# A change to a kernel

A Trainium2 kernel in Tile for eight cores. Each change is traced through the code before it is run; then its result is given, and at the end why.

## The inputs

From the reference program:

~~~python
D_MODEL = 1024
BATCH = 1
SEQ = 512
DEPTH = 1
HEAD_DIM = 64
NSA_HEADS = D_MODEL // 2 // HEAD_DIM
NSA_KV_GROUPS = 2
CMP_BLOCK = 32
CMP_STRIDE = 16
CMP_HIDDEN = 256
SEL_BLOCK = 64
SEL_TOPN = 16
NSA_WINDOW = 512
SWA_HEADS = D_MODEL // 2 // HEAD_DIM
SWA_KV_HEADS = 2
SWA_WINDOW = 128
REL_BUCKETS = 32
REL_MAX_DIST = 128
MEM_LEN = 256
XATTN_HEADS = 4
XATTN_HEAD_DIM = D_MODEL // XATTN_HEADS
D_FF = ((8 * D_MODEL // 3 + 127) // 128) * 128
NSA_WIDTH = NSA_HEADS * HEAD_DIM
NSA_KV_WIDTH = NSA_KV_GROUPS * HEAD_DIM
SWA_WIDTH = SWA_HEADS * HEAD_DIM
SWA_KV_WIDTH = SWA_KV_HEADS * HEAD_DIM
IN_WIDTH = NSA_WIDTH + 6 * NSA_KV_WIDTH + 3 * NSA_HEADS + SWA_WIDTH + 2 * SWA_KV_WIDTH + 2 * D_MODEL
Q_BLOCK = 128
EPS = 1e-6
NEG_INF = -1e30
FORCE = 1e4
kernel_name = 'hybrid_nsa_swa_sink_macaron_layer'
~~~

The reference program's inputs, by name, type and shape, before any split over the cores:

~~~text
x: bfloat16 [1, 512, 1024]
mem: bfloat16 [1, 256, 1024]
norm_ffn1: bfloat16 [1, 1024]
w1_gate: bfloat16 [1, 1024, 2816]
w1_up: bfloat16 [1, 1024, 2816]
w1_down: bfloat16 [1, 2816, 1024]
norm_mix: bfloat16 [1, 1024]
w_in: bfloat16 [1, 1024, 4120]
cmp_pe_k: bfloat16 [1, 32, 64]
cmp_w1_k: bfloat16 [1, 2048, 256]
cmp_w2_k: bfloat16 [1, 256, 64]
cmp_pe_v: bfloat16 [1, 32, 64]
cmp_w1_v: bfloat16 [1, 2048, 256]
cmp_w2_v: bfloat16 [1, 256, 64]
attn_sinks: bfloat16 [1, 8]
rel_bias: bfloat16 [32, 16]
w_up_a: bfloat16 [1, 512, 1024]
w_up_b: bfloat16 [1, 512, 1024]
w_out: bfloat16 [1, 1024, 1024]
norm_xattn: bfloat16 [1, 1024]
norm_mem: bfloat16 [1, 1024]
w_xq: bfloat16 [1, 1024, 1024]
w_xkv: bfloat16 [1, 1024, 2048]
w_xo: bfloat16 [1, 1024, 1024]
norm_ffn2: bfloat16 [1, 1024]
w2_gate: bfloat16 [1, 1024, 2816]
w2_up: bfloat16 [1, 1024, 2816]
w2_down: bfloat16 [1, 2816, 1024]
norm_final: bfloat16 [1024]
~~~

## The kernel

This version passes the check below. Parts that the changes do not touch are left out, as marked.

~~~python
import math
from contextlib import ExitStack
import numpy as np
import ml_dtypes
import concourse.bass as bass
from concourse import mybir
BF = mybir.dt.bfloat16
F32 = mybir.dt.float32
H = mybir.dt.float16
ACT = mybir.ActivationFunctionType
ALU = mybir.AluOpType
AX = mybir.AxisListType
GROUPS = [list(range(8))]
ALL = ("core_a", "core_b", "hbm")
D = 1024
EPS = 1e-6
NEG = -1e30
TABW = 1024
FS = 64.0
def input_shard_spec():
    return {
        "w1_gate": (None, None, ALL),
# ... lines 23 to 32 left out
def _bucket(d):
    d = np.maximum(d, 0)
    dm = np.maximum(d, 1).astype(np.float32)
    large = 16 + (np.log(dm / np.float32(16)) / np.float32(math.log(8.0)) * 16).astype(np.int32)
    large = np.minimum(large, 31)
    return np.where(d < 16, d, large)
# ... lines 39 to 54 left out
        for half in range(2):
# ... lines 56 to 58 left out
    for half in range(2):
# ... lines 60 to 62 left out
def kernel(tc, ins, outs):
    nc = tc.nc
    V, A, PE, G, SP = nc.vector, nc.scalar, nc.tensor, nc.gpsimd, nc.sync
# ... lines 66 to 69 left out
    W = {k: v[0] for k, v in ins.items() if len(v.shape) == 3}
    pid = nc.sync.partition_id()
    pidg = nc.gpsimd.partition_id()
    with ExitStack() as es:
# ... lines 74 to 76 left out
        dr = es.enter_context(tc.tile_pool(name="dr", bufs=1, space=bass.MemoryType.DRAM))
        pp = es.enter_context(tc.psum_pool(name="pp", bufs=6))
        pt = es.enter_context(tc.psum_pool(name="pt", bufs=2))
        def S(name, shape, dt=BF, tag=None, bufs=1):
            return sb.tile(shape, dt, name=name, tag=tag or name, bufs=bufs)
        def PS(shape, dt=F32):
            return pp.tile(shape, dt, name="ps", tag="ps")
        def PT(shape, dt=BF):
            return pt.tile(shape, dt, name="pst", tag="pst")
        def preload(f):
            A.preload_act_table(f)
        def fmaj(k):
            return W[k].rearrange("(k p) n -> p k n", p=128)
# ... lines 90 to 94 left out
        A.dma_start(out=rows1[:], in_=ins["norm_ffn1"][0].rearrange("(k p) -> k p", p=128))
        A.dma_start(out=cst[:, 0:128], in_=cst_d[:, 0:128])
        ident, idrev, rep, sel = cst[:, 0:128], cst[:, 128:256], cst[0:64, 256:512], cst[:, 512:536]
        def ffn_w(i, tag):
            t = S(f"wf{i}", [128, 8704], tag=tag)
            return (t[:, 0:2816].rearrange("p (k n) -> p k n", k=8), t[:, 2816:5632].rearrange("p (k n) -> p k n", k=8),
                    t[:, 5632:8704].rearrange("p (k n) -> p k n", k=3))
        def gu_load(i, wg, wu, h, n=4):
            for wt, k in ((wg, f"w{i}_gate"), (wu, f"w{i}_up")):
                SP.dma_start(out=wt[:, n * h:n * h + n, :], in_=fmaj(k)[:, n * h:n * h + n, :])
        def down_load(i, wd):
            SP.dma_start(out=wd[:, 0:2, :], in_=W[f"w{i}_down"][0:256, :].rearrange("(k p) n -> p k n", p=128))
            SP.dma_start(out=wd[0:96, 2, :], in_=W[f"w{i}_down"][256:352, :])
# ... lines 108 to 150 left out
        def wgs_load(j):
            SP.dma_start(out=wGs[:, :, j, :],
                         in_=W["w_in"][:, 2072 + D * j:2072 + D * j + D].rearrange("(k p) (c n) -> c p k n", p=128, c=8)[bass.ds(pid, 1)].squeeze(0))
        SP.dma_start(out=wAB[:, 0:4, 0:512], in_=win[:, 0:4, 0:512])
        fence_d = dr.tile([1, 256], BF, name="fence_d")
        fence_h = dr.tile([1, 256], H, name="fence_h")
        nf = [0]
        def fence(ap):
            SP.dma_start(out=(fence_d if ap.dtype == BF else fence_h)[0:1, 8 * nf[0]:8 * nf[0] + 8], in_=ap)
            nf[0] += 1
# ... lines 161 to 169 left out
        idh = S("idh", [128, 128], H)
# ... lines 171 to 177 left out
        def warm(n):
            ps = PT([128, 512], F32)
            for _ in range(n):
                PE.matmul(ps[:, 0:384], ident, cst[:, 0:384], start=True, stop=True)
# ... lines 182 to 184 left out
        for _ in range(8):
            PE.matmul(psz[:], wz[:, 0:128], wz[:], start=True, stop=True)
        def gcol(n):
            return gF[:, {3: 0, 1: 8, 2: 16, 4: 24, 5: 32}[n]:][:, 0:8]
        def sumsq(tiles, ss, t0):
            for t, xx in enumerate(tiles):
                junk = S(f"jk{nf[0]}{t0}{t}", [128, D], tag=f"jk{t % 2}")
                if t % 2 == 0:
                    A.activation(junk[:], xx, ACT.Square, accum_out=ss[:, t0 + t:t0 + t + 1])
                else:
                    V.scalar_tensor_tensor(junk[:], xx, 1.0, xx, ALU.mult, ALU.mult, accum_out=ss[:, t0 + t:t0 + t + 1])
        def rdiag(ss, n, nt):
            rt = S(f"rt{n}", [128, nt], F32)
            A.activation(rt[:], ss[:], ACT.Sqrt, bias=epst[:], scale=1.0 / D)
            rr = S(f"rr{n}", [128, nt], F32)
            V.reciprocal(rr[:], rt[:])
            dg = [wk.tile([128, 128], H, name=f"dg{t}", tag=f"dg{t}", bufs=1) for t in range(nt)]
            for t in range(nt):
                V.tensor_scalar(dg[t][:], ident, rr[:, t:t + 1], None, ALU.mult)
            return dg
# ... lines 205 to 210 left out
        NV = 5
        def xpose(a):
            for t in range(2):
                pv, pa = PS([128, NV, 128], BF), (PT if a else PS)([128, 8 - NV, 128], BF)
                for ft in range(8):
                    PE.transpose((pv[:, ft, :] if ft < NV else pa[:, ft - NV, :]), xa[a][:, t, 128 * ft:128 * ft + 128], ident)
                hv = hT[a].rearrange("p k (r t q) -> p t k q r", r=4, t=2)[:, t]
                for lo, hi in ([(0, 2), (2, NV)] if a == 0 and t == 1 else [(0, NV)]):
                    V.tensor_tensor(hv[:, lo:hi], pv[:, lo:hi].rearrange("p k (q r) -> p k q r", r=4),
                                    g1F[:, lo:hi].unsqueeze(2).unsqueeze(3).to_broadcast([128, hi - lo, 32, 4]), ALU.mult)
                for ft in range(NV, 8):
                    A.activation(hv[:, ft], pa[:, ft - NV, :].rearrange("p (q r) -> p q r", r=4), ACT.Copy, scale=g1F[:, ft:ft + 1])
        sizes = [128, 128, 96]
        act = [None, None]
        def gate_up(wg, wu, mov, ms, hooks=()):
            pg = {m: PS([128, 2, 256]) for m in ms}
            for k in range(8):
                if k >= 2 and k - 2 < len(hooks):
                    hooks[k - 2]()
                for m in ms:
                    for j, wt in enumerate((wg, wu)):
                        PE.matmul(pg[m][:sizes[m], j, :], wt[:, k, 128 * m:128 * m + sizes[m]], mov(k),
                                  start=(k == 0 and j == 0), stop=(k == 7), skip_group_check=True)
            return pg
        def silu(a, pg, ms, rb=None):
            zts, sgs = {}, {}
            for m in ms:
                z = sizes[m]
                sgs[m] = wk.tile([128, 256], H, name="sg", tag="sg", bufs=3)
                gate = pg[m][:z, 0, :]
                if rb is not None:
                    zts[m] = wk.tile([128, 2, 256], H, name="zt", tag="zt", bufs=3)
# ... lines 243 to 250 left out
        def down_mm(a, wd, fts):
            pss = [PS([128, 2, 256]) for _ in range(len(fts) // 2)]
            for ks in ((0, 1), (2,)):
                for n, ft in enumerate(fts):
                    for kk in ks:
                        PE.matmul(pss[n // 2][:, n % 2, :], wd[:sizes[kk], kk, 128 * ft:128 * ft + 128], act[a][:sizes[kk], kk, :],
                                  start=(kk == 0 and n % 2 == 0), stop=(kk == 2), skip_group_check=True)
            return pss
        def down_out(part, pss, nft=4):
            for n, ps in enumerate(pss):
                w = min(2, nft - 2 * n)
                dst = part[:, :, 2 * n:2 * n + w, :].rearrange("p s f i -> p f s i")
                src = ps[:, 0:w].rearrange("p f (s i) -> p f s i", s=8)
                if n % 2 == 0:
                    A.copy(dst, src)
                else:
                    V.tensor_copy(dst, src)
        def down_all(wd, split):
            tiles = [[PS([128, 2, 256]) for _ in range((n + 1) // 2)] for n in split]
            where = [(p, n) for p in range(2) for n in range(split[p])]
            for ks in ((0, 1), (2,)):
                for ft, (p, n) in enumerate(where):
                    for kk in ks:
                        PE.matmul(tiles[p][n // 2][:, n % 2, :], wd[:sizes[kk], kk, 128 * ft:128 * ft + 128], act[1][:sizes[kk], kk, :],
                                  start=(kk == 0 and n % 2 == 0), stop=(kk == 2), skip_group_check=True)
            return tiles
        def a2a(cc, recv, part, n):
            return cc.remote_dma_broadcast_einops(recv, part[:].rearrange("p s f i -> p s (f i)"),
                                                  remote_sem=cc.sems[n], rearrange="R p S f -> S p R f")
        def new_act(i):
            for a in range(2):
                act[a] = S(f"act{i}{a}", [128, 3, 256], H, tag=f"act{a}")
            last = i == 2 and [S("part2_10", [128, 8, 5, 32], H, tag="hT"), S("part2_11", [128, 8, 3, 32], H, tag="part11")]
            return [[S(f"part{i}_{a}{p}", [128, 8, 4, 32], H, tag=f"part{a}{p}") for p in range(2)] if i == 1 or a == 0 else last
                    for a in range(2)]
        def rsum(recv, first=None, res=None, cutf=4):
            out = []
            spans = [(0, cutf), (cutf, 8)]
            for lo, hi in spans:
                ps = PS([128, hi - lo, 32])
                if first is not None:
                    for ft in range(lo, hi):
                        PE.matmul(ps[:, ft - lo, :], first[:, 128 * ft:128 * ft + 128], ident[0:32, 0:32],
                                  start=(ft == lo), stop=False, skip_group_check=True)
                else:
                    PE.matmul(ps[:], idh[:], res[:, lo:hi, :], start=True, stop=False, skip_group_check=True)
                out.append(ps)
            for p in range(2):
                for q in range(8):
                    PE.matmul(out[p][:].rearrange("p f i -> p (f i)"), id32[:], recv[p][:, q, :],
                              start=False, stop=(q == 7), skip_group_check=True)
            return out
        tab = S("tab", [8, 2, TABW], tag="wxo")
        tabd = dr.tile([8, 2, TABW], BF, name="tabd")
        NK = [256, 512]
# ... lines 306 to 309 left out
        def mid_consts():
            gps = PT([128, 44])
            PE.transpose(gps[:], rows[:], ident[0:44, 0:44])
            V.tensor_copy(gT[:], gps[:])
            G.tensor_copy(gF[:, 0:8], gT[:, 0:8])
            G.tensor_scalar(gF[:, 8:16], gT[:, 8:16], 1.0 / 16, None, ALU.mult)
            G.tensor_scalar(gF[:, 16:24], gT[:, 16:24], 1.0 / 32, None, ALU.mult)
            G.tensor_scalar(gF[:, 24:32], gT[:, 24:32], 1.0 / 16, None, ALU.mult)
            G.tensor_scalar(gF[:, 32:40], gT[:, 32:40], 1.0 / 64, None, ALU.mult)
            G.tensor_copy(kcS[:, :, :, 62], gT[:, 40:44].rearrange("p (j m) -> p j m", j=2))
            G.memset(kcS[:, :, :, 63], 0.0)
        def mid_tab(w, hh):
            ps = PT([8, 512], F32)
            PE.matmul(ps[:], relp[:, 8 * w:8 * w + 8],
                      onehot[:, w * TABW + 512 * hh:w * TABW + 512 * hh + 512], start=True, stop=True)
            A.copy(tab[:, w, 512 * hh:512 * hh + 512], ps[:])
        G.tensor_copy(sinkf[:], sink_bf[:])
        G.tensor_copy(relp[:].rearrange("p (w h g) -> p w h g", w=2, h=4), relaug[:].rearrange("p (w g h) -> p w h g", w=2, g=2))
        G.tensor_scalar(nsink[:], sinkf[:], -1.0, None, ALU.mult)
        G.tensor_copy(idh[:], ident)
        G.tensor_scalar(id32[:], ident, FS, None, ALU.mult)
        xpose(0)
# ... lines 332 to 334 left out
        def stats(a):
            sumsq([xa[a][:, t, :] for t in range(2)], ss0, 2 * a)
        def stats0():
            stats(1)
            dgs.extend(rdiag(ss0, 0, 4))
            preload(ACT.Silu)
        def spread0():
            psr = PT([128, 4, 128], F32)
            for t in range(4):
                PE.matmul(psr[:, t, :], onesh[:], dgs[t][:], start=True, stop=True, skip_group_check=True)
            for a in range(2):
                V.tensor_copy(rrb[:, a, :].rearrange("p (r t q) -> p t q r", r=4, t=2),
                              psr[:, 2 * a:2 * a + 2, :].rearrange("p t (q r) -> p t q r", r=4))
        dgs = []
        mov1 = [lambda k, a=a: hT[a][:, k, :] for a in range(2)]
        stats(0)
        pg0 = gate_up(w1g, w1u, mov1[0], (0, 1, 2), [lambda: None, lambda: (xpose(1), stats0())] + [lambda: None] * 3 + [spread0])
        silu(0, pg0, (0, 1, 2), rrb[:, 0, :].rearrange("p (r i) -> p r i", r=8))
        pg1 = gate_up(w1g, w1u, mov1[1], (0,))
# ... lines 354 to 365 left out
        if True:
            es_c = ExitStack()
            cc = es_c.enter_context(tc.collective(replica_groups=GROUPS, shared_outs=[rv[0][0][:], rv[0][1][:], rv[1][0][:], rv[1][1][:], ka[:], va[0][:], va[1][:], big[:]], sems=12))
            inc = [None] * 12
            AI = {(0, 0): 0, (1, 0): 1, (0, 1): 10, (1, 1): 11}
            def down(a, wd, part, p):
                pss = down_mm(a, wd, [4 * p + f for f in range(4)])
                down_out(part[a][p], pss)
                n = AI[a, p]
                inc[n] = a2a(cc, rv[a][p][:], part[a][p], n)
            def get(a):
                for p in range(2):
                    cc.wait_inc(cc.sems[AI[a, p]], inc[AI[a, p]], acquire=[rv[a][p][:]])
            skip = lambda: None
            pg1 = gate_up(w1g, w1u, mov1[1], (1,), [mid_consts, skip, lambda: mid_tab(0, 0), skip, lambda: mid_tab(0, 1)])
            silu(1, pg1, (1,), rrb[:, 1, :].rearrange("p (r i) -> p r i", r=8))
            SP.dma_start(out=wAB[:, 4:8, 0:512], in_=win[:, 4:8, 0:512])
            down(0, w1d, part, 0)
            down(0, w1d, part, 1)
            fence(part[0][0][0:1, 7, 3, 0:8])
            for j in range(2):
                SP.dma_start(out=wkv[:, :, j, :],
                             in_=W["w_xkv"].rearrange("(k p) (j c n) -> c p k j n", p=128, j=2, c=8)[bass.ds(pid, 1), :, :, j, :].squeeze(0))
            sumsq(memt, ss3, 0)
            pg1 = gate_up(w1g, w1u, mov1[1], (2,), [lambda: mid_tab(1, 0), skip, skip, lambda: mid_tab(1, 1)])
            silu(1, pg1, (2,), rrb[:, 1, :].rearrange("p (r i) -> p r i", r=8))
            get(0)
# ... lines 393 to 396 left out
            def kvraw(a):
                ps = rsum(rv[a], xo_own[:, a, :])
                sq = wk.tile([128, 8, 32], BF, name="sq", tag="sq", bufs=1)
                for p in range(2):
                    sl = slice(4 * p, 4 * p + 4)
                    V.tensor_tensor(hr[a][p][:], ps[p][:], gcol(1)[:, sl].unsqueeze(2).to_broadcast([128, 4, 32]), ALU.mult)
                    A.activation(sq[:, sl, :], ps[p][:], ACT.Square)
                return ps, sq
            kowns = []
            def kproj(a, sq, nxt=None):
                psk = PS([128, 5, 32])
                for k0 in (0, 4):
                    for j, (wt, c0) in enumerate(cols):
                        for k in range(k0, k0 + 4):
                            PE.matmul(psk[:, j, :], wt[:, k, c0:c0 + 128], hr[a][k // 4][:, k % 4, :], start=(k == 0 and j == 0), stop=(k == 7),
                                      skip_group_check=True)
                    if k0 == 0:
                        psn = PT([128, 32], F32)
                        for k in range(8):
                            PE.matmul(psn[:], ones[:], sq[:, k, :], start=(k == 0), stop=(k == 7))
                rt = wk.tile([128, 32], F32, name="frt", tag="frt")
# ... lines 418 to 420 left out
                rr = wk.tile([128, 32], F32, name="frr", tag="frr")
                V.reciprocal(rr[:], rt[:])
                kown = wk.tile([128, 160], H, name="kown", tag="kown")
                V.tensor_tensor(kown[:].rearrange("p (j i) -> p j i", j=5), psk[:], rr[:].unsqueeze(1).to_broadcast([128, 5, 32]), ALU.mult)
                kowns.append(kown)
                inc[2 + 2 * a] = cc.remote_dma_broadcast_einops(ka[:, a], kown[:], remote_sem=cc.sems[2 + 2 * a], repeat="R p f -> S p R f")
                for p in range(2):
                    V.tensor_tensor(h2[:, a, 4 * p:4 * p + 4, :], hr[a][p][:], rr[:].unsqueeze(1).to_broadcast([128, 4, 32]), ALU.mult)
            def vproj(a):
                psv = PS([96, 128])
                for k in range(8):
                    for j, (wt, c0) in enumerate([(wAB, 896), (wAB, 1152), (wC, 664)]):
                        PE.matmul(psv[32 * j:32 * j + 32, :], h2[:, a, k, :], wt[:, k, c0:c0 + 128], start=(k == 0), stop=(k == 7),
                                  skip_group_check=True)
                vown = wk.tile([96, 128], H, name="vown", tag="vown")
                A.copy(vown[:], psv[:])
                inc[3 + 2 * a] = cc.remote_dma_broadcast_einops(va[a][:].rearrange("p t b c -> p (t b) c"), vown[:],
                                                                remote_sem=cc.sems[3 + 2 * a],
                                                                repeat="R (x i) c -> S (i R) x c", sizes={"i": 16, "x": 6})
            def keep(a, ps):
                for p in range(2):
                    A.activation(x1h[:, 4 * p:4 * p + 4, 32 * a:32 * a + 32], ps[p][:], ACT.Copy, scale=2.0)
# ... lines 443 to 445 left out
            for p in range(2):
                down_out(part[1][p], pd[p])
                inc[AI[1, p]] = a2a(cc, rv[1][p][:], part[1][p], AI[1, p])
            fence(part[1][1][0:1, 7, 3, 0:8])
            tap = tabd[:]
            for hd in range(4):
# ... lines 452 to 455 left out
            cw2 = S("cw2", [128, 2, 2, 64])
            for j, k in enumerate("kv"):
                SP.dma_start(out=cw1[:, j], in_=W[f"cmp_w1_{k}"].rearrange("(m p) n -> p m n", p=128))
                SP.dma_start(out=cw2[:, j], in_=W[f"cmp_w2_{k}"].rearrange("(m p) n -> p m n", p=128))
            memT = S("memT", [128, 8, 256], H)
            def mem_t(fts):
                for ft in fts:
                    ps = PS([128, 256])
                    for t in range(2):
                        PE.matmul(ps[:, 128 * t:128 * t + 128], memt[t][:, 128 * ft:128 * ft + 128], dg3[t][:], start=True, stop=True)
                    if ft % 2:
                        A.activation(memT[:, ft, :], ps[:], ACT.Copy, scale=gcol(3)[:, ft:ft + 1])
                    else:
                        V.tensor_scalar(memT[:, ft, :], ps[:], gcol(3)[:, ft:ft + 1], None, ALU.mult)
            kvo = S("kvo", [128, 512], H)
            def mem_k():
                ps = PS([128, 256])
                for k in range(8):
                    PE.matmul(ps[:], wkv[:, k, 0, :], memT[:, k, :], start=(k == 0), stop=(k == 7))
                A.copy(kvo[:, 0:256], ps[:])
            def mem_v(ps, t):
                for k in range(8):
                    PE.matmul(ps[:, 128 * t:128 * t + 128], memT[:, k, 128 * t:128 * t + 128], wkv[:, k, 1, :], start=(k == 0), stop=(k == 7))
# ... lines 479 to 490 left out
            for a in (0,):
                cc.wait_inc(cc.sems[2 + 2 * a], inc[2 + 2 * a], acquire=[ka[:, a]])
                cc.wait_inc(cc.sems[3 + 2 * a], inc[3 + 2 * a], acquire=[va[a][:]])
            V.tensor_copy(kmg[:].rearrange("p r (j i) -> p r j i", j=2)[:, :, :, 0:32], ka[:, 0, :, 0:64].rearrange("p r (j i) -> p r j i", j=2))
            for a in range(2):
                inc[6 + a] = cc.remote_dma_broadcast_einops(hB[:, a], h2[:, a].rearrange("p f i -> p (f i)"), remote_sem=cc.sems[6 + a],
                                                            repeat="R p f -> S p R f")
            cc.wait_inc(cc.sems[4], inc[4], acquire=[ka[:, 1]])
            cc.wait_inc(cc.sems[5], inc[5], acquire=[va[1][:]])
        qa = S("qa", [128, 2, 4, 32], H)
        qb = S("qb", [128, 2, 4, 32], H)
        def qproj(q, wt, c0):
            psq = PS([128, 4, 64])
            for m in range(4):
                for g in range(2):
                    for k in range(8):
                        PE.matmul(psq[64 * g:64 * g + 64, m, :], wt[:, k, c0 + 256 * g + 64 * m:c0 + 256 * g + 64 * m + 64], h2[:, :, k, :],
                                  start=(k == 0), stop=(k == 7))
            V.tensor_scalar(q[:], psq[:].rearrange("p m (a i) -> p a m i", a=2), 0.125, None, ALU.mult)
        fence(kowns[1][0:1, 0:8])
        wgs_load(1)
        KM = [(0, 0), (1, 0), (0, 1), (1, 1)]
        MK = [(0, 0), (0, 1), (1, 0), (1, 1)]
        def lin(wt, kk, src, order=KM, res=None, done=None, mid=None):
            out = [PS([128, 4, 64]) for _ in range(2)]
            if res is not None:
                for p in range(2):
                    PE.matmul(out[p][:].rearrange("p f i -> p (f i)"), idh[:], res[:, 4 * p:4 * p + 4, :].rearrange("p f i -> p (f i)"),
                              start=True, stop=False, skip_group_check=True)
            for n, (p, kh) in enumerate(order):
                if 4 * kh >= kk:
                    continue
                if n == 2 and mid is not None:
                    mid()
                for f in range(4):
                    for k in range(4 * kh, 4 * kh + 4):
                        PE.matmul(out[p][:, f, :], wt[:, k, 512 * p + 128 * f:512 * p + 128 * f + 128], src[:, k, :],
                                  start=(res is None and k == 0 and f == 0), stop=(k == kk - 1), skip_group_check=True)
                if done is not None and 4 * kh + 4 == kk:
                    done(p, out[p])
            return out
# ... lines 532 to 535 left out
        NMT = S("nmt", [128, 4, 4], F32)
        DEN = S("dent", [128, 4, 4], F32)
        SCT = S("sct", [128, 4, 4], F32)
        def kview(g, j, k0, k1):
            for h in range(2):
                i0, i1 = max(k0 // 8, 32 * h) - 32 * h, min(k1 // 8, 32 * h + 32) - 32 * h
                if i0 < i1:
                    yield 256 * h + 8 * i0 - k0, 8 * (i1 - i0), ka[64 * g:64 * g + 64, h, :, 32 * j + i0:32 * j + i1].rearrange("p r i -> p i r")
        def stage1(u):
# ... lines 545 to 547 left out
            n = NK[half] - k0
            ps = PS([128, 512])
            PE.matmul(ps[:, :n], idrev, bias[br == 3][g][:, 512 - n:512], start=True, stop=False, skip_group_check=True)
            for o, w, kv in kview(g, kj, k0, NK[half]):
                PE.matmul(ps[:, o:o + w], q[64 * g:64 * g + 64, half].rearrange("p m i -> p (m i)"), kv, start=False, stop=True,
                          skip_group_check=True)
            nm = NMT[:, hg, br:br + 1]
            V.tensor_reduce(nm, ps[:, :n], AX.X, ALU.max, negate=True)
            if br == 3:
                V.tensor_tensor(nm, nm, nsink[:, g:g + 1], ALU.min)
            P = wk.tile([128, 512], H, name="P", tag="P", bufs=3)
            A.activation(P[:, :n], ps[:, :n], ACT.Exp, bias=nm, accum_out=DEN[:, hg, br:br + 1])
            return P, n
        def stage2(u, P, n):
            nb = (n + 127) // 128
            w = min(n, 128)
            tp = PT([128, 4, 128], H)
            for b in range(nb):
                PE.transpose(tp[:w, b, :], P[:, 128 * b:128 * b + w], idh[:])
            pT = wk.tile([128, 4, 128], H, name="pT", tag="pT", bufs=3)
            if u[0] == 3:
                A.copy(pT[:w, :nb, :], tp[:w, :nb, :])
            else:
                V.tensor_copy(pT[:w, :nb, :], tp[:w, :nb, :])
            return pT, nb
        def stage3(u, pT, nb, oo):
            br, half, g = u
            for b in range(nb):
                if br == 0:
                    n = 15 if half == 0 else 31
                    PE.matmul(oo, pT[:n, b, :], vc[:n, g, :], start=True, stop=True, skip_group_check=True)
                else:
                    kb = KB0[half] // 128 if br == 3 else 0
                    PE.matmul(oo, pT[:, b, :], va[(kb + b) // 2][:, br - 1, (kb + b) % 2, 64 * g:64 * g + 64], start=(b == 0), stop=(b == nb - 1),
                              skip_group_check=True)
        def finish(o16, half, g, oT):
            for par in range(2):
                PE.matmul(oT[64 * par:64 * par + 64, 2 * g:2 * g + 2, 32 * half:32 * half + 32], o16[:],
                          idh[:].rearrange("p (a b i) -> p b a i", a=2, b=2)[:, par], start=True, stop=True, skip_group_check=True)
        oo = [PS([128, 6, 64]) for _ in range(2)]
        P_ = {}
        def s1(u):
            P_[u] = stage1(u)
        def tr(u):
            P_[u] = stage2(u, *P_[u])
        def ov(u):
            stage3(u, *P_[u], seg(u[1], u[0], u[2]))
        def seg(half, br, g):
            return oo[1 - half if br == 3 else half][:, 2 * br - 2 + g, :]
        o16s = [wk.tile([128, 64], H, name="o16", tag="o16", bufs=4) for _ in range(4)]
        es_o = [wk.tile([128, 2], F32, name="es_o", tag="es_o", bufs=2) for _ in range(2)]
        def swa(half):
            hs = slice(2 * half, 2 * half + 2)
            es_in = wk.tile([128, 2], F32, name="es_in", tag="es_in")
            V.tensor_tensor(es_in[:], NMT[:, hs, 3], sinkf[:], ALU.add)
            A.activation(es_o[half][:], es_in[:], ACT.Exp)
        def swa_out(half):
            hs = slice(2 * half, 2 * half + 2)
            V.tensor_tensor(SCT[:, hs, 3], DEN[:, hs, 3], es_o[half][:], ALU.add)
            V.reciprocal(SCT[:, hs, 3], SCT[:, hs, 3])
            for g in range(2):
                V.tensor_scalar(o16s[2 * half + g][:], seg(half, 3, g), SCT[:, 2 * half + g, 3:4], None, ALU.mult)
        qproj(qb, wC, 24)
        psg = PS([64, 24])
        for a in range(2):
            for k in range(8):
# ... lines 614 to 633 left out
        mkv = S("mkv", [128, 8, 512], H, tag="hT")
        gt = PS([128, 2, 24])
        for half in range(2):
            PE.matmul(gt[:, half, :], rep[:, 128 * half:128 * half + 128], gth[:], start=True, stop=True)
        s1((2, 0, 0))
        tr((1, 0, 0))
        psp = PS([128, 4, 64])
        for j in range(2):
            for ht in range(2):
                for m in range(2):
                    PE.matmul(psp[:, 2 * j + ht, :], cw1[:, j, m, 128 * ht:128 * ht + 128], kcS[:, j, m, :], start=(m == 0), stop=(m == 1))
        V.tensor_copy(cpart[:], psp[:])
        inc[8] = cc.remote_dma_broadcast_einops(cB, cpart[:].rearrange("p a n -> p (a n)"), remote_sem=cc.sems[8], repeat="R p f -> S p R f")
        late = []
        wup = S("wup", [128, 2, 4, D], tag="r1")
        wout = S("wout", [128, 8, D], tag="w1")
        wxq = S("wxq", [128, 8, D])
        wxo = S("wxo", [128, 8, D])
        rowsl = [(wup[:, j], k, i) for j, k in ((1, "w_up_b"), (0, "w_up_a")) for i in range(4)]
        rowsl += [(wt, k, i) for wt, k in ((wout, "w_out"), (wxq, "w_xq"), (wxo, "w_xo")) for i in range(8)]
        for n in range(0, 32, 3):
            grp = rowsl[n:n + 3]
            while grp:
# ... lines 657 to 659 left out
                grp = grp[c:]
            late.append(wt[0:1, i:i + 1, 0:8])
            if n < 30:
                fence(late[-2] if n else cpart[0:1, 0, 0:8])
        w2g, w2u, w2d = ffn_w(2, "w2")
        gu_load(2, w2g, w2u, 0)
        gsel = S("gsel", [128, 2, 24], F32)
        for half in range(2):
# ... lines 668 to 675 left out
        for half in range(2):
# ... lines 677 to 682 left out
        for a in range(2):
            cc.wait_inc(cc.sems[6 + a], inc[6 + a], acquire=[hB[:, a]])
        psx = {}
        def gate_part(j, h):
            if h == 0:
                psx[j] = PS([128, 2, 8, 32])
            for k in range(4 * h, 4 * h + 4):
                PE.matmul(psx[j][:], wGs[:, k, j, :], hB[:, :, :, 32 * k:32 * k + 32], start=(k == 0), stop=(k == 7))
            if h == 1:
                A.activation(gsh[:, :, 64 * j:64 * j + 64].rearrange("p r (a i) -> p a r i", a=2), psx[j][:], ACT.Tanh, scale=0.5)
# ... lines 693 to 699 left out
        ov((2, 0, 1))
        cc.wait_inc(cc.sems[8], inc[8], acquire=[cB])
        psh = PS([128, 4, 64])
        for r in range(8):
            PE.matmul(psh[:].rearrange("p a n -> p (a n)"), idh[:], cB[:, r, :], start=(r == 0), stop=(r == 7))
        s1((1, 1, 1))
        tr((3, 1, 1))
        ov((3, 1, 0))
        swa(1)
        pbias = S("pbias", [128, 4], F32)
        V.tensor_copy(pbias[:], psh[:, :, 62])
        hx = S("hx", [128, 4, 62], F32, tag="jk0")
        V.tensor_tensor(hx[:], psh[:, :, 0:62], pbias[:].unsqueeze(2).to_broadcast([128, 4, 62]), ALU.add)
        hu = S("hu", [128, 4, 62], F32, tag="jk1")
        s1((2, 1, 0))
        V.scalar_tensor_tensor(hu[:], hx[:], 0.044715, hx[:], ALU.mult, ALU.mult)
        V.scalar_tensor_tensor(hu[:], hu[:], 1.0, hx[:], ALU.add, ALU.mult)
        tr((1, 1, 0))
        hth = S("hth", [128, 4, 62], F32, tag="xown")
        A.activation(hth[:], hu[:], ACT.Tanh, scale=math.sqrt(2.0 / math.pi))
        hid = S("hid", [128, 4, 2, 31], H)
        V.scalar_tensor_tensor(hid[:].rearrange("p a g n -> p (a g n)"), hth[:].rearrange("p a n -> p (a n)"), 1.0,
                               hx[:].rearrange("p a n -> p (a n)"), ALU.add, ALU.mult)
        s1((2, 1, 1))
        ov((3, 1, 1))
        gate_part(1, 0)
        tr((1, 1, 1))
        ov((1, 1, 0))
        psc = PS([128, 31])
        for g in range(2):
            for ht in range(2):
                PE.matmul(psc[64 * g:64 * g + 64, :], cw2[:, 0, ht, :], hid[:, ht, g, :], start=(ht == 0), stop=(ht == 1))
        A.activation(kcT[:], psc[:], ACT.Copy, scale=0.5)
        psw = PS([31, 2, 64])
        for g in range(2):
            for ht in range(2):
                PE.matmul(psw[:, g, :], hid[:, 2 + ht, g, :], cw2[:, 1, ht, :], start=(ht == 0), stop=(ht == 1))
        A.activation(vc[:], psw[:], ACT.Copy, scale=0.5)
        gate_part(1, 1)
        inc[9] = cc.remote_dma_broadcast_einops(gall, gsh[:], remote_sem=cc.sems[9], rearrange="R p S f -> S p R f")
        cc.wait_inc(cc.sems[9], inc[9], acquire=[gall])
        es_c.close()
        V.reciprocal(SCT[:, 0:2, 1:3], DEN[:, 0:2, 1:3])
        V.tensor_tensor(SCT[:, 0:2, 1:3], SCT[:, 0:2, 1:3], gates[:, 0, 1:3].rearrange("p b g -> p g b"), ALU.mult)
        t1s = [wk.tile([128, 64], F32, name="t1", tag="t1", bufs=4) for _ in range(4)]
        t2s = [wk.tile([128, 64], F32, name="t2", tag="t2", bufs=4) for _ in range(4)]
        order = [(h, g) for h in range(2) for g in range(2)]
        def comb(half):
            for g in range(2):
                A.activation(t1s[2 * half + g][:], seg(half, 1, g), ACT.Copy, scale=SCT[:, 2 * half + g, 1:2])
            for g in range(2):
                V.scalar_tensor_tensor(t2s[2 * half + g][:], seg(half, 2, g), SCT[:, 2 * half + g, 2:3], t1s[2 * half + g][:], ALU.mult, ALU.add)
        swa_out(1)
        tr((2, 1, 0))
        psC = [PS([128, 2, 31]) for _ in range(2)]
        PC = wk.tile([128, 4, 32], H, name="PC", tag="PC", bufs=1)
        CN = [15, 31]
        for half in range(2):
            n = CN[half]
            b0 = 512 - NK[half] + 31
            for g in range(2):
                PE.matmul(psC[g][:, half, :n], idrev, bias[0][g][:, b0:b0 + 16 * (n - 1) + 1:16], start=True, stop=False, skip_group_check=True)
                PE.matmul(psC[g][:, half, :n], qa[64 * g:64 * g + 64, half].rearrange("p m i -> p (m i)"), kcT[64 * g:64 * g + 64, :n],
                          start=False, stop=True, skip_group_check=True)
        for half in range(2):
            n = CN[half]
            for g in range(2):
                V.tensor_reduce(NMT[:, 2 * half + g, 0:1], psC[g][:, half, :n], AX.X, ALU.max, negate=True)
        for half in range(2):
            n = CN[half]
            for g in range(2):
                hg = 2 * half + g
                A.activation(PC[:, hg, :n], psC[g][:, half, :n], ACT.Exp, bias=NMT[:, hg, 0:1], accum_out=DEN[:, hg, 0:1])
        tr((2, 1, 1))
        ov((1, 1, 1))
        oTBp = PS([128, 4, 64])
        for half in range(2):
            for g in range(2):
                finish(o16s[2 * half + g], half, g, oTBp)
        V.tensor_copy(oTb[:], oTBp[:])
        ov((2, 1, 0))
        comb(0)
        psv2 = PS([128, 256])
        mem_v(psv2, 0)
        ov((2, 1, 1))
        V.reciprocal(SCT[:, 2:4, 1:3], DEN[:, 2:4, 1:3])
        V.tensor_tensor(SCT[:, 2:4, 1:3], SCT[:, 2:4, 1:3], gates[:, 1, 1:3].rearrange("p b g -> p g b"), ALU.mult)
        tpC = PT([128, 4, 128], H)
        pTC = wk.tile([32, 4, 128], H, name="pTC", tag="pTC", bufs=1)
        for half in range(2):
            for g in range(2):
                PE.transpose(tpC[:CN[half], 2 * half + g, :], PC[:, 2 * half + g, :CN[half]], idh[:])
        V.tensor_copy(pTC[:15, 0:2, :], tpC[:15, 0:2, :])
        V.tensor_copy(pTC[:31, 2:4, :], tpC[:31, 2:4, :])
        mem_v(psv2, 1)
        V.reciprocal(SCT[:, :, 0], DEN[:, :, 0])
        V.tensor_tensor(SCT[:, :, 0].rearrange("p (a g) -> p a g", a=2), SCT[:, :, 0].rearrange("p (a g) -> p a g", a=2), gates[:, :, 0], ALU.mult)
        ooC = PS([128, 4, 64])
        for half in range(2):
            for g in range(2):
                PE.matmul(ooC[:, 2 * half + g, :], pTC[:CN[half], 2 * half + g, :], vc[:CN[half], g, :], start=True, stop=True,
                          skip_group_check=True)
        comb(1)
        A.copy(kvo[:, 256:512], psv2[:])
        preload(ACT.Sqrt)
        with tc.collective(replica_groups=GROUPS, shared_outs=[mkv[:]], sems=1) as cc:
            i2 = cc.remote_dma_broadcast_einops(mkv[:], kvo[:], remote_sem=cc.sems[0], repeat="R p f -> S p R f")
            cc.wait_inc(cc.sems[0], i2, acquire=[mkv[:]])
        mg = [S(f"mg{j}", [128, 8, 64], H) for j in range(2)]
        oTAp = []
        def last_o(p, ps):
            if p:
                return
            oTAp.append(PS([128, 4, 64]))
            for h, g in order:
                o16 = wk.tile([128, 64], H, name="o16", tag="o16", bufs=4)
                V.scalar_tensor_tensor(o16[:], ooC[:, 2 * h + g, :], SCT[:, 2 * h + g, 0:1], t2s[2 * h + g][:], ALU.mult, ALU.add)
                finish(o16, h, g, oTAp[0])
            V.tensor_copy(oTa[:], oTAp[0][:])
        psb = lin(wup[:, 1], 4, oTb, KM, None, last_o)
        for p in range(2):
            sl = slice(4 * p, 4 * p + 4)
            V.scalar_tensor_tensor(mg[1][:, sl, :], gall[:, sl, 64:128], 1.0, psb[p][:], ALU.add, ALU.mult)
        psa = lin(wup[:, 0], 4, oTa)
        mrg = S("mrg", [128, 8, 64], H)
        for p in range(2):
            sl = slice(4 * p, 4 * p + 4)
            V.scalar_tensor_tensor(mg[0][:, sl, :], gall[:, sl, 0:64], 1.0, psa[p][:], ALU.add, ALU.mult)
            V.tensor_tensor(mrg[:, sl, :], mg[0][:, sl, :], mg[1][:, sl, :], ALU.add)
        x2h = S("x2h", [128, 8, 64], H)
        x3h = S("x3h", [128, 8, 64], H)
        xg2 = S("xg2", [128, 8, 64], H, tag="hh", bufs=2)
        sq2 = wk.tile([128, 8, 64], BF, name="sq", tag="sq", bufs=1)
        def out2(p, ps):
            sl = slice(4 * p, 4 * p + 4)
            V.tensor_tensor(xg2[:, sl, :], ps[:], gcol(2)[:, sl].unsqueeze(2).to_broadcast([128, 4, 64]), ALU.mult)
            A.activation(sq2[:, sl, :], ps[:], ACT.Square, scale=0.5)
        ps2 = lin(wout, 8, mrg, MK, x1h, out2)
        xrt = S("xrt", [128, 2], F32)
        def stat2():
            psr = PT([128, 1], F32)
            for c in range(2):
                for k in range(8):
                    PE.matmul(psr[64 * c:64 * c + 64, :], sq2[:, k, :], ones[:, 0:1], start=(k == 0), stop=(k == 7))
            A.activation(xrt[:, 0:1], psr[:], ACT.Sqrt, bias=epst[:], scale=1.0 / D)
            preload(ACT.Exp)
            V.reciprocal(xrt[:, 1:2], xrt[:, 0:1])
        psq = lin(wxq, 8, xg2, mid=stat2)
        qxt = S("qx", [128, 8, 64], H, tag="mg0")
        qx = [qxt[:, 4 * p:4 * p + 4, :] for p in range(2)]
        V.tensor_copy(qx[0], psq[0][:])
        V.tensor_copy(qx[1], psq[1][:])
        rr2 = xrt[:, 1:2]
        pss = [PS([128, 256]) for _ in range(2)]
        for hd in range(4):
            for k in range(2):
                PE.matmul(pss[hd // 2][64 * (hd % 2):64 * (hd % 2) + 64, :], qx[hd // 2][:, 2 * (hd % 2) + k, :], mkv[:, 2 * hd + k, 0:256],
                          start=(k == 0), stop=(k == 1))
        warm(4)
        px, xm, xd = [], [], []
        pxt = S("px", [128, 2, 256], H, tag="mg1")
        for j in range(2):
            px.append(pxt[:, j, :])
            xm.append(S(f"xm{j}", [128, 1], F32))
            xd.append(S(f"xd{j}", [128, 2], F32))
            V.tensor_reduce(xm[j][:], pss[j][:], AX.X, ALU.max, negate=True)
            V.tensor_tensor(xm[j][:], xm[j][:], rr2, ALU.mult)
            A.activation(px[j], pss[j][:], ACT.Exp, bias=xm[j][:], scale=rr2, accum_out=xd[j][:, 0:1])
        for p in range(2):
            A.activation(x2h[:, 4 * p:4 * p + 4, :], ps2[p][:], ACT.Copy, scale=0.5)
        preload(ACT.Sqrt)
        pxTt = S("pxT", [128, 2, 2, 128], H, tag="mrg")
        pxT = [pxTt[:, j] for j in range(2)]
        for j in range(2):
            V.reciprocal(xd[j][:, 1:2], xd[j][:, 0:1])
            V.tensor_scalar(px[j], px[j], xd[j][:, 1:2], None, ALU.mult)
        for j in range(2):
            tp = PT([128, 2, 128], H)
            for t in range(2):
                PE.transpose(tp[:, t, :], px[j][:, 128 * t:128 * t + 128], idh[:])
            V.tensor_copy(pxT[j], tp[:])
            if j == 0:
                warm(1)
        warm(2)
        ox = S("ox", [128, 8, 64], H, tag="kvo")
        for j in range(2):
            pso = PS([128, 4, 64])
            for hd in (2 * j, 2 * j + 1):
                for dt in range(2):
                    for t in range(2):
                        PE.matmul(pso[:, 2 * (hd % 2) + dt, :], mkv[:, 2 * hd + dt, 256 + 128 * t:256 + 128 * t + 128],
                                  pxT[j][:, t, 64 * (hd % 2):64 * (hd % 2) + 64], start=(t == 0), stop=(t == 1))
            if j == 0:
                A.copy(ox[:, 0:4, :], pso[:])
            else:
                V.tensor_copy(ox[:, 4:8, :], pso[:])
        xg4 = [S(f"xg4{p}", [128, 4, 64], H) for p in range(2)]
        sq4 = wk.tile([128, 8, 64], BF, name="sq", tag="sq", bufs=1)
        def out3(p, ps):
            sl = slice(4 * p, 4 * p + 4)
            V.tensor_tensor(xg4[p][:], ps[:], gcol(4)[:, sl].unsqueeze(2).to_broadcast([128, 4, 64]), ALU.mult)
            A.activation(sq4[:, sl, :], ps[:], ACT.Square)
        hAt = S("hA", [128, 2, 8, 256], H, tag="wxq")
        hA = [hAt[:, p] for p in range(2)]
        rrA = S("rrA", [128, 8, 64], F32, tag="kmg")
        with tc.collective(replica_groups=GROUPS, shared_outs=[hAt[:], rrA[:]], sems=3) as cc:
            incs = []
            def out3x(p, ps):
                out3(p, ps)
                incs.append(cc.remote_dma_broadcast_einops(hA[p], xg4[p][:].rearrange("p f i -> p (f i)"),
                                                           remote_sem=cc.sems[p], repeat="R p f -> S p R f"))
                if p == 0:
                    fence(xg4[0][0:1, 3, 0:8])
                    gu_load(2, w2g, w2u, 1)
            ps3 = lin(wxo, 8, ox, MK, x2h, out3x)
            psr = PT([128, 64], F32)
            for k in range(8):
                PE.matmul(psr[:], ones[:], sq4[:, k, :], start=(k == 0), stop=(k == 7))
            rt4 = wk.tile([128, 64], F32, name="frt", tag="frt")
            A.activation(rt4[:], psr[:], ACT.Sqrt, bias=epss[:, 0:1], scale=1.0 / (256 * D))
            preload(ACT.Silu)
            rr4 = S("rr4", [128, 64], F32)
            V.reciprocal(rr4[:], rt4[:])
            ir = cc.remote_dma_broadcast_einops(rrA[:], rr4[:], remote_sem=cc.sems[2], repeat="R p f -> S p R f")
            for p in range(2):
                A.copy(x3h[:, 4 * p:4 * p + 4, :], ps3[p][:])
            warm(5)
            for p in range(2):
                cc.wait_inc(cc.sems[p], incs[p], acquire=[hA[p]])
            fence(hA[0][0:1, 7, 0:8])
            down_load(2, w2d)
            cc.wait_inc(cc.sems[2], ir, acquire=[rrA[:]])
        part = new_act(2)
        mov2 = [lambda k, a=a: hA[k // 4][:, :, 64 * (k % 4) + 32 * a:64 * (k % 4) + 32 * a + 32] for a in range(2)]
        rv2 = [[S(f"recv20{p}", [128, 8, 128], H, tag=f"rv0{p}") for p in range(2)],
               [S("recv210", [128, 8, 160], H, tag="wxo"), S("recv211", [128, 8, 96], H, tag="rv11")]]
        cutf = [4, 5]
        y = S("y", [128, 2, 8, 32], H, tag="mg0")
        fs = [[slice(0, 128 * cutf[a]), slice(128 * cutf[a], D)] for a in range(2)]
        ytt = [S(f"yt{a}", [32, D], tag=f"jk{a}") for a in range(2)]
        yt = [[ytt[a][:, f] for f in fs[a]] for a in range(2)]
        yat = [S(f"ya{a}", [32, 8 * D], tag=("r1", "w1")[a]) for a in range(2)]
        yv = [[yat[a][:, 8 * f.start:8 * f.stop].rearrange("p (r f) -> p r f", r=8) for f in fs[a]] for a in range(2)]
        ov = outs[0][0].rearrange("(a i r) d -> a i r d", a=2, r=8)
        pg = gate_up(w2g, w2u, mov2[0], (0, 1, 2))
        silu(0, pg, (0, 1, 2), rrA[:, :, 0:32])
        pg = gate_up(w2g, w2u, mov2[1], (0,))
        silu(1, pg, (0,), rrA[:, :, 32:64])
        with tc.collective(replica_groups=GROUPS, shared_outs=[rv2[0][0][:], rv2[0][1][:], rv2[1][0][:], rv2[1][1][:], yat[0][:], yat[1][:]], sems=8) as cc:
            inc2 = {}
            def down2(a, p):
                down_out(part[a][p], down_mm(a, w2d, [4 * p + f for f in range(4)]))
                send2(a, p)
            def send2(a, p):
                n = (0, 1, 4, 5)[2 * a + p]
                inc2[a, p] = (n, a2a(cc, rv2[a][p][:], part[a][p], n))
            def get2(a):
                for p in range(2):
                    n, i = inc2[a, p]
                    cc.wait_inc(cc.sems[n], i, acquire=[rv2[a][p][:]])
            def tail1(a):
                c = cutf[a]
                ps = rsum(rv2[a], None, x3h[:, :, 32 * a:32 * a + 32], c)
                sq = wk.tile([128, 8, 32], BF, name="sq", tag="sq", bufs=1)
                for p, sl in enumerate((slice(0, c), slice(c, 8))):
                    A.activation(sq[:, sl, :], ps[p][:], ACT.Square)
                    V.tensor_tensor(y[:, a, sl, :], ps[p][:], gcol(5)[:, sl].unsqueeze(2).to_broadcast([128, sl.stop - sl.start, 32]), ALU.mult)
                return sq
            def tail2(a, sq):
                c = cutf[a]
                ps = PS([32, 1])
                yps = [PT([32, 128 * n], H) for n in (c, 8 - c)]
                for p, (lo, hi) in enumerate(((0, c), (c, 8))):
                    for k in range(lo, hi):
                        PE.matmul(ps[:], sq[:, k, :], ones[:, 0:1], start=(k == 0), stop=(k == 7))
                    for k in range(lo, hi):
                        PE.transpose(yps[p][:, 128 * (k - lo):128 * (k - lo) + 128], y[:, a, k, :], idh[:])
                rt = wk.tile([32, 2], F32, name="yrt", tag="yrt")
                A.activation(rt[:, 0:1], ps[:], ACT.Sqrt, bias=epss[0:32, 1:2], scale=1.0 / (4096 * D))
# ... lines 979 to 981 left out
            def gather(a):
                iy = []
                for p in range(2):
                    n = (2, 3, 6, 7)[2 * a + p]
                    iy.append((n, cc.remote_dma_broadcast_einops(yv[a][p], yt[a][p], remote_sem=cc.sems[n], repeat="R p f -> S p R f")))
                for p in range(2):
                    cc.wait_inc(cc.sems[iy[p][0]], iy[p][1], acquire=[yv[a][p]])
            def store(a):
                for p in range(2):
                    (SP, (SP, A)[a])[p].dma_start(out=ov[a, :, :, fs[a][p]], in_=yv[a][p])
# ... lines 992 to 994 left out
            for m in (1, 2):
                pg = gate_up(w2g, w2u, mov2[1], (m,))
                silu(1, pg, (m,), rrA[:, :, 32:64])
            preload(ACT.Sqrt)
            pd = down_all(w2d, (5, 3))
# ... lines 1000 to 1012 left out
~~~

## The check

Each version is built for the chip and then run in the instruction-level simulator with its race detector on. The run must end, and the outputs must be finite and agree with the reference within bounds. A version can fail by a data race, a semaphore race, a deadlock, NaN or inf, wrong values, a read of memory that it has not written, or a refusal by the build. The simulator fills memory that was never written with NaN and refuses most reads of bytes that still belong to an earlier tile. Tile gives a tile its slot at its first write; tiles of one tag take their slots in the order in which the code first writes them, while other ready work may be reordered; a deadlock over slots is found when the kernel is built.

## Change 1, to the kernel above

~~~diff
--- before.py
+++ after.py
@@ -744,9 +744,10 @@
         t1s = [wk.tile([128, 64], F32, name="t1", tag="t1", bufs=4) for _ in range(4)]
         t2s = [wk.tile([128, 64], F32, name="t2", tag="t2", bufs=4) for _ in range(4)]
         order = [(h, g) for h in range(2) for g in range(2)]
-        def comb(half):
+        def comb_a(half):
             for g in range(2):
                 A.activation(t1s[2 * half + g][:], seg(half, 1, g), ACT.Copy, scale=SCT[:, 2 * half + g, 1:2])
+        def comb_v(half):
             for g in range(2):
                 V.scalar_tensor_tensor(t2s[2 * half + g][:], seg(half, 2, g), SCT[:, 2 * half + g, 2:3], t1s[2 * half + g][:], ALU.mult, ALU.add)
         swa_out(1)
@@ -778,19 +779,22 @@
                 finish(o16s[2 * half + g], half, g, oTBp)
         V.tensor_copy(oTb[:], oTBp[:])
         ov((2, 1, 0))
-        comb(0)
+        comb_a(0)
+        comb_v(0)
         psv2 = PS([128, 256])
         mem_v(psv2, 0)
         ov((2, 1, 1))
         V.reciprocal(SCT[:, 2:4, 1:3], DEN[:, 2:4, 1:3])
         V.tensor_tensor(SCT[:, 2:4, 1:3], SCT[:, 2:4, 1:3], gates[:, 1, 1:3].rearrange("p b g -> p g b"), ALU.mult)
+        comb_a(1)
         tpC = PT([128, 4, 128], H)
         pTC = wk.tile([32, 4, 128], H, name="pTC", tag="pTC", bufs=1)
         for half in range(2):
             for g in range(2):
                 PE.transpose(tpC[:CN[half], 2 * half + g, :], PC[:, 2 * half + g, :CN[half]], idh[:])
         V.tensor_copy(pTC[:15, 0:2, :], tpC[:15, 0:2, :])
-        V.tensor_copy(pTC[:31, 2:4, :], tpC[:31, 2:4, :])
+        A.copy(pTC[:31, 2:4, :], tpC[:31, 2:4, :])
+        comb_v(1)
         mem_v(psv2, 1)
         V.reciprocal(SCT[:, :, 0], DEN[:, :, 0])
         V.tensor_tensor(SCT[:, :, 0].rearrange("p (a g) -> p a g", a=2), SCT[:, :, 0].rearrange("p (a g) -> p a g", a=2), gates[:, :, 0], ALU.mult)
@@ -799,7 +803,6 @@
             for g in range(2):
                 PE.matmul(ooC[:, 2 * half + g, :], pTC[:CN[half], 2 * half + g, :], vc[:CN[half], g, :], start=True, stop=True,
                           skip_group_check=True)
-        comb(1)
         A.copy(kvo[:, 256:512], psv2[:])
         preload(ACT.Sqrt)
         with tc.collective(replica_groups=GROUPS, shared_outs=[mkv[:]], sems=1) as cc:
@@ -893,25 +896,33 @@
                 A.copy(ox[:, 0:4, :], pso[:])
             else:
                 V.tensor_copy(ox[:, 4:8, :], pso[:])
-        xg4 = [S(f"xg4{p}", [128, 4, 64], H) for p in range(2)]
+        xg4 = [S(f"xg4{q}", [128, 2, 64], H) for q in range(4)]
         sq4 = wk.tile([128, 8, 64], BF, name="sq", tag="sq", bufs=1)
-        def out3(p, ps):
-            sl = slice(4 * p, 4 * p + 4)
-            V.tensor_tensor(xg4[p][:], ps[:], gcol(4)[:, sl].unsqueeze(2).to_broadcast([128, 4, 64]), ALU.mult)
-            A.activation(sq4[:, sl, :], ps[:], ACT.Square)
-        hAt = S("hA", [128, 2, 8, 256], H, tag="wxq")
-        hA = [hAt[:, p] for p in range(2)]
+        hAt = S("hA", [128, 4, 8, 128], H, tag="wxq")
+        hA = [hAt[:, q] for q in range(4)]
         rrA = S("rrA", [128, 8, 64], F32, tag="kmg")
-        with tc.collective(replica_groups=GROUPS, shared_outs=[hAt[:], rrA[:]], sems=3) as cc:
+        with tc.collective(replica_groups=GROUPS, shared_outs=[hAt[:], rrA[:]], sems=5) as cc:
             incs = []
-            def out3x(p, ps):
-                out3(p, ps)
-                incs.append(cc.remote_dma_broadcast_einops(hA[p], xg4[p][:].rearrange("p f i -> p (f i)"),
-                                                           remote_sem=cc.sems[p], repeat="R p f -> S p R f"))
-                if p == 0:
-                    fence(xg4[0][0:1, 3, 0:8])
-                    gu_load(2, w2g, w2u, 1)
-            ps3 = lin(wxo, 8, ox, MK, x2h, out3x)
+            ps3 = []
+            for q in range(4):
+                ps = PS([128, 2, 64])
+                PE.matmul(ps[:].rearrange("p f i -> p (f i)"), idh[:], x2h[:, 2 * q:2 * q + 2, :].rearrange("p f i -> p (f i)"),
+                          start=True, stop=False, skip_group_check=True)
+                ps3.append(ps)
+            for q, ps in enumerate(ps3):
+                sl = slice(2 * q, 2 * q + 2)
+                for kh in range(2):
+                    for f in range(2):
+                        for k in range(4 * kh, 4 * kh + 4):
+                            PE.matmul(ps[:, f, :], wxo[:, k, 256 * q + 128 * f:256 * q + 128 * f + 128], ox[:, k, :],
+                                      start=False, stop=(k == 7), skip_group_check=True)
+                V.tensor_tensor(xg4[q][:], ps[:], gcol(4)[:, sl].unsqueeze(2).to_broadcast([128, 2, 64]), ALU.mult)
+                incs.append(cc.remote_dma_broadcast_einops(hA[q], xg4[q][:].rearrange("p f i -> p (f i)"),
+                                                           remote_sem=cc.sems[q], repeat="R p f -> S p R f"))
+                A.activation(sq4[:, sl, :], ps[:], ACT.Square)
+                if q % 2 == 0:
+                    fence(xg4[q][0:1, 1, 0:8])
+                    gu_load(2, w2g, w2u, 2 + q // 2, 2)
             psr = PT([128, 64], F32)
             for k in range(8):
                 PE.matmul(psr[:], ones[:], sq4[:, k, :], start=(k == 0), stop=(k == 7))
@@ -920,17 +931,17 @@
             preload(ACT.Silu)
             rr4 = S("rr4", [128, 64], F32)
             V.reciprocal(rr4[:], rt4[:])
-            ir = cc.remote_dma_broadcast_einops(rrA[:], rr4[:], remote_sem=cc.sems[2], repeat="R p f -> S p R f")
-            for p in range(2):
-                A.copy(x3h[:, 4 * p:4 * p + 4, :], ps3[p][:])
+            ir = cc.remote_dma_broadcast_einops(rrA[:], rr4[:], remote_sem=cc.sems[4], repeat="R p f -> S p R f")
+            for q in range(4):
+                A.copy(x3h[:, 2 * q:2 * q + 2, :], ps3[q][:])
             warm(5)
-            for p in range(2):
-                cc.wait_inc(cc.sems[p], incs[p], acquire=[hA[p]])
-            fence(hA[0][0:1, 7, 0:8])
+            for q in range(4):
+                cc.wait_inc(cc.sems[q], incs[q], acquire=[hA[q]])
+            fence(rr4[0:1, 0:4].bitcast(H))
             down_load(2, w2d)
-            cc.wait_inc(cc.sems[2], ir, acquire=[rrA[:]])
+            cc.wait_inc(cc.sems[4], ir, acquire=[rrA[:]])
         part = new_act(2)
-        mov2 = [lambda k, a=a: hA[k // 4][:, :, 64 * (k % 4) + 32 * a:64 * (k % 4) + 32 * a + 32] for a in range(2)]
+        mov2 = [lambda k, a=a: hA[k // 2][:, :, 64 * (k % 2) + 32 * a:64 * (k % 2) + 32 * a + 32] for a in range(2)]
         rv2 = [[S(f"recv20{p}", [128, 8, 128], H, tag=f"rv0{p}") for p in range(2)],
                [S("recv210", [128, 8, 160], H, tag="wxo"), S("recv211", [128, 8, 96], H, tag="rv11")]]
         cutf = [4, 5]
~~~

### Trace

1. The hunks in diff order.
 - `comb` is split into `comb_a` (ScalarE, `t1s`) and `comb_v` (VectorE, `t2s`). They read `oo` through `seg`, and `SCT`.
 - `comb_a(1)` moves up to just after the scaling of `SCT[:, 2:4, 1:3]`. `comb_v(1)` moves before `mem_v(psv2, 1)`, and the second `pTC` copy goes from VectorE to ScalarE. The old `comb(1)` call goes.
 - `xg4` becomes four [128, 2, 64] tiles, `hAt` becomes [128, 4, 8, 128] on tag `wxq`, and `sems` goes from 3 to 5.
 - `lin(wxo, ...)` becomes an inline loop over four PSUM tiles, with four broadcasts, two fences and two half-size `gu_load` calls.
 - `rrA` uses semaphore 4. The `x3h` copies, the waits and `mov2` go to quarters. The fence on `hA[0]` becomes a fence on `rr4` bitcast to fp16.

2. Is `comb_a(1)` early for its operands? It reads `seg(1, 1, g)`, which is `oo[1][:, 0 + g, :]`. `ov((1, 1, 0))` stands before `psc`, and `ov((1, 1, 1))` stands before `oTBp`. The scale is `SCT[:, 2:4, 1]`, written by the reciprocal and the gate multiply on the two lines above. Those need `DEN[:, 2:4, 1:3]`, whose last writer is `s1((2, 1, 1))`, much earlier. All writers precede the read in the traced code, so Tile records the dependencies.

3. `comb_v(1)` reads `seg(1, 2, g)` = `oo[1][:, 2 + g, :]`, written by `ov((2, 1, 0))` and `ov((2, 1, 1))`, both above. It has one PSUM tensor, one SBUF tensor (`t1s[2 + g]`) and a pointer scalar, within the one-PSUM-input limit. No later `ov` writes `oo`. The consumer of `t2s[2]` and `t2s[3]` is `last_o`, later in the code. The four `t1s` and four `t2s` have four slots each, so no slot is awaited.

4. `A.copy(pTC[:31, 2:4, :], tpC[:31, 2:4, :])`: ScalarE may read PSUM, and the destination is SBUF. The transposes for half 1 write 31 rows of `tpC` slots 2 and 3, so no unwritten row is read. `tpC` takes 4·128·2 = 1024 bytes, one bank, which VectorE also reads for slots 0 and 1. Could the two reads collide? The Trainium skill's PSUM page makes even two reads of one bank by different engines a collision, but Tile serializes same-bank pairs of two engines within a tensor, so that closes. The two copies write disjoint columns of `pTC`, and the `ooC` matmuls come after both.

5. PSUM slots for the inline loop. The pool has 6. The `ps` tiles before it are `ps2` (2), `psq` (2), `pss` (2), `pso` (2). Releases: `ps2` after `out2` and the `x2h` copies, `psq` after the `qx` copies, `pss` after the Exp, `pso` after the `ox` copies. All these stand above the four new identity matmuls. Four new tiles are live at once, at most 6, and none of the earlier releases depends on them. The following `gate_up` wants three, and gets the third after an `x3h` copy, which waits for matmuls and a VectorE read that stand above it. No cycle.

6. Accumulation. For each q the identity matmul writes 128 fp32 columns (512 bytes) with `start=True`, setting bits over the whole tile. The tiles occupy separate banks, so the four open groups do not clear each other. All later matmuls have `start=False`.
 - q=0: f=0 with k 0..3, f=1 with k 0..3, then k 4..7 for each; weight columns 0..255.
 - q=1: columns 256..511. q=3: 768 + 128·1 + 128 = 1024, exactly the width of `wxo`.
 Each column receives residual plus eight products. Residual rows `x2h[:, 2q:2q+2]` name the same feature tiles 2q+f, and `gcol(4)[:, sl]` has two columns against `[128, 2, 64]`. Values match the old loop.

7. Evacuation. VectorE multiplies `ps` into `xg4[q]`, ScalarE squares `ps` into `sq4[:, sl, :]`, and later copies it into `x3h`. The three accesses share a bank on two engines, and Tile orders them. `sq4` is complete (sl 0:2 to 6:8) before the `ones` matmuls. `x3h` is written in full as well.

8. Broadcast shape: source `xg4[q]` flattens to [128, 128], and the destination `hA[q]` is [128, 8, 128], which fits `"R p f -> S p R f"`. `hAt` has 4·8·128·2 = 8192 bytes, as before, in a `wxq` slot of 16384. `xg4` totals 4·256 = 1024 bytes, as before. The last read of `wxq` is `psq`, well above.

9. Semaphores: q uses 0..3, `rrA` uses 4, and `sems=5` covers these. Each gets one broadcast and one wait with its own `incs[q]` or `ir`. No increment of one can meet another's wait, and every `hA[q]` is acquired before `mov2`.

10. `mov2`: k=0 reads `hA[0][:, :, 32a : 32a+32]`. k=3 reads `hA[1]` from 64 + 32a. k=7 reads `hA[3]` from 64 + 32a, ending at 128 for a=1, in bounds. Inside a quarter the order is f·64 + i, so k = 2q + f is the right feature tile, and the shape stays [128, 8, 32].

11. Weights: `gu_load(2, ..., 0)` covers k 0:4. q=0 gives h=2, n=2, so 4:6. q=2 gives h=3, so 6:8. All eight k are loaded once. `fence(xg4[q][0:1, 1, 0:8])` reads 8 written fp16 values.

12. Does the fence buffer overflow? It has 256 / 8 = 32 places. Printed calls: 3 in the first collective region and after it, 10 in the `n` loop (n = 0..27), and now 3, so 16. Further calls in left-out lines cannot be counted, but sixteen places remain.

13. `fence(rr4[0:1, 0:4].bitcast(H))`: four fp32 are 16 bytes, eight fp16, matching the 8-element destination if the bitcast rescales the innermost count. The dtype H picks `fence_h`, and both sides are fp16, so SP's queue sees no cast. `rr4` is written by the reciprocal above.

14. Could that fence carry a NaN? The low half of an fp32 mantissa seen as fp16 has all exponent bits set in about 1 of 32 cases. Four values per core on eight cores make 32 chances, so such a pattern is likely somewhere. The printed code never reads `fence_h` back, so no output depends on it. Whether a finite check also looks at a raw DMA copy is not settled by the code, and the Trainium skill does not say. This stays an open risk, not a finding.

15. The fence no longer waits for `hA[0]`. Is `down_load` then unsafe? It writes `w2d`, columns 5632:8704 of the `w2` tile, disjoint from `wg` and `wu`, and the consumer `down_mm` depends on it through Tile. The fence only paces the load.

16. Weighing: the data paths, slots, indices and semaphores all close. The riskiest new access is the bitcast fence on `rr4`, which closes for data because nothing reads `fence_h`. What remains is the bitcast itself and a possible finite check on its meaningless fp16 bits, which would be met as E. The forecast is a pass.

Verdict before the run: it passes the check (chance of passing: 70 in 100).

### Result

The version produced NaN or inf.

~~~text
concourse.bass_interp.WorkerFailure: Worker process crashed during simulation: 7 (exit code 1)
Worker 7 raised bass_rust.NonfiniteError: rr4_1898 has 1 nan elements, 12.5%
~~~

## Trying a fix

Step 14 named this fault: `rr4_1898` is the source of the bitcast fence, and 12.5% is one of its eight fp16 halves, on worker 7. The fence needs a finite fp16 or bf16 source; `x3h`, copied after `rr4` in the code, keeps the load late without waiting for `hA`.

~~~diff
--- before.py
+++ after.py
@@ -938,5 +938,5 @@
             for q in range(4):
                 cc.wait_inc(cc.sems[q], incs[q], acquire=[hA[q]])
-            fence(rr4[0:1, 0:4].bitcast(H))
+            fence(x3h[0:1, 7, 0:8])
             down_load(2, w2d)
             cc.wait_inc(cc.sems[4], ir, acquire=[rrA[:]])
~~~

The fence now copies eight genuine fp16 values, written by the `x3h` copy of quarter 3, so no mantissa bits are read as numbers. Shape, dtype and fence count stay as they were, and nothing later overwrites `x3h`. The remaining risk is a second fault in the quartered broadcasts or the moved combination that the early stop hid. Slots, columns and semaphore numbers close on paper, so a pass is likely. Chance of passing: 86 in 100.

The patched version passed the check.

The run confirms that reading `rr4` as eight fp16 halves was the fault, and no second one showed; the patched version was not run on a chip. The patch cures it: the fence copies real fp16 values. What it removes is the read that the check rejects; no printed line used the copied bytes, so no printed result changes. It gives up the tie to `rr4`, since the `x3h` copies do not depend on it. `fence(sq4[0:1, 7, 0:8])`, bf16 through `fence_d`, would be another place; it was not run.

## Why change 1 failed

The simulator checks what a DMA reads, under the dtype of the access, even when nothing printed reads the destination back; this is read from the message and the passing repair. The fp32 values need not be bad: the repaired version passes with the same `rr4`. Before the change the fence read `hA[0]`, a genuine fp16 tile, so no value was cut in two.

On a chip only the checker objects: the fence is a same-dtype copy of 16 bytes into a scratch row that no printed line uses.

The trace in hindsight. Step 14 reached the cause and then let it go. It called such a pattern "likely somewhere" and closed with "This stays an open risk, not a finding". Thirty-two chances at 1 in 32 give about 64% for at least one hit, so the step's own number pointed to a failure by NaN or inf, if the simulator checks such a copy, against the 70 given for a pass. Step 16 repeated the slip: it let the fence close "because nothing reads `fence_h`".

What was assumed is that a finite check might look only at outputs. The check's own text lists NaN or inf as a failure apart from wrong values, which was enough to weigh the `bitcast(H)` higher.

Step 13 checked the sizes, the dtype and the writer of that fence, which hold, but not the bits. Step 12's count is right: two fences under `if True:` and one on `kowns` just after that block, with ten and three more making 16. The patched version keeps that count. The first collective itself stays open until `es_c.close()`.

To carry over. When a change bitcasts fp32 data to fp16 for a copy, ask whether the halves can have all exponent bits set: this simulator rejects a NaN in the DMA's read even if nothing uses the copied bytes.
